# A change to a kernel

A Trainium2 kernel in raw Bass. Each change is traced through the code before it is run; then its result is given, and at the end why.

## The inputs

From the reference program:

~~~python
D_MODEL = 1024
BATCH = 1
SEQ = 1024
DEPTH = 1
CHUNK = 64
Q_BLOCK = 128
MIX_WIDTH = D_MODEL
MLA_HEADS = 4
QK_NOPE_DIM = 128
QK_ROPE_DIM = 64
V_HEAD_DIM = 128
Q_LORA_RANK = 256
KV_LORA_RANK = 128
MLA_WIDTH = MLA_HEADS * V_HEAD_DIM
POOL_WIDTH = MIX_WIDTH - MLA_WIDTH
POOL_WINDOWS = (2, 4, 8, 16)
POOL_GROUPS = len(POOL_WINDOWS)
POOL_GROUP_DIM = POOL_WIDTH // POOL_GROUPS
IN_COLS = Q_LORA_RANK + KV_LORA_RANK + QK_ROPE_DIM + POOL_WIDTH
D_FF = ((8 * D_MODEL + 3 * 256 - 1) // (3 * 256)) * 256
ROPE_THETA = 10000.0
EPS = 1e-6
SM_SCALE = (QK_NOPE_DIM + QK_ROPE_DIM) ** -0.5
N_MOD = 6
kernel_name = "hybrid_mla_pool_adaln_block"
_drawn_inputs = setup_inputs
def setup_inputs(seed: int = 0) -> dict:
    key = jax.random.key(seed)
    ks = jax.random.split(key, 24)
    f32 = jnp.float32
    nrm = lambda k, shape, s: jax.random.normal(k, shape, f32) * s
    gain = lambda k, shape: 1.0 + 0.05 * jax.random.normal(k, shape, f32)
    x = jax.random.normal(ks[0], (BATCH, SEQ, D_MODEL), f32)
    c = jax.random.normal(ks[1], (BATCH, D_MODEL), f32)
    offset = jax.random.randint(ks[2], (BATCH, 1), 0, 8192, dtype=jnp.int32)
    positions = offset + jnp.arange(SEQ, dtype=jnp.int32)[None, :]
    return {
        "x": x,
        "c": c,
        "positions": positions,
        "w_ada": nrm(ks[3], (DEPTH, D_MODEL, N_MOD * D_MODEL), 0.5 * D_MODEL ** -0.5),
        "b_ada": nrm(ks[4], (DEPTH, N_MOD * D_MODEL), 0.02),
        "g_mix": gain(ks[5], (DEPTH, D_MODEL)),
        "w_in": nrm(ks[6], (DEPTH, D_MODEL, IN_COLS), D_MODEL ** -0.5),
        "g_q": gain(ks[7], (DEPTH, Q_LORA_RANK)),
        "g_kv": gain(ks[8], (DEPTH, KV_LORA_RANK)),
        "w_uq": nrm(ks[9], (DEPTH, Q_LORA_RANK, MLA_HEADS, QK_NOPE_DIM + QK_ROPE_DIM), Q_LORA_RANK ** -0.5),
        "w_uk": nrm(ks[10], (DEPTH, KV_LORA_RANK, MLA_HEADS, QK_NOPE_DIM), KV_LORA_RANK ** -0.5),
        "w_uv": nrm(ks[11], (DEPTH, KV_LORA_RANK, MLA_HEADS, V_HEAD_DIM), KV_LORA_RANK ** -0.5),
        "w_pool": nrm(ks[12], (DEPTH, POOL_GROUPS, POOL_GROUP_DIM, POOL_GROUP_DIM), POOL_GROUP_DIM ** -0.5),
        "pool_scale": gain(ks[13], (DEPTH, POOL_WIDTH)),
        "w_o": nrm(ks[14], (DEPTH, MIX_WIDTH, D_MODEL), MIX_WIDTH ** -0.5),
        "g_ffn": gain(ks[15], (DEPTH, D_MODEL)),
        "w_gate": nrm(ks[16], (DEPTH, D_MODEL, D_FF), D_MODEL ** -0.5),
        "w_up": nrm(ks[17], (DEPTH, D_MODEL, D_FF), D_MODEL ** -0.5),
        "w_down": nrm(ks[18], (DEPTH, D_FF, D_MODEL), D_FF ** -0.5),
        "g_final": gain(ks[19], (D_MODEL,)),
    }
def setup_inputs(seed=0):
    import zlib
    import numpy as np
    out = dict(_drawn_inputs(seed))
    spreads = {}
    factors = {'g_mix': 5.294,
     'g_q': 8.0,
     'g_kv': 8.0,
     'w_uk': 2.846,
     'pool_scale': 5.703,
     'g_ffn': 3.862}
    for name, (base, spread) in spreads.items():
        noise = np.random.default_rng([zlib.crc32(name.encode()), seed]).standard_normal(out[name].shape)
        drawn = base * np.exp(spread * noise) if base else spread * noise
        out[name] = __import__('jax').numpy.asarray(drawn.astype(out[name].dtype))
    for name, factor in factors.items():
        out[name] = (out[name] * factor).astype(out[name].dtype)
    return out
~~~

## The kernel

This version passes the check below. Parts that the changes do not touch are left out, as marked.

~~~python
from contextlib import ExitStack
import numpy as np
import concourse.bass as bass
from concourse import mybir
ALU = mybir.AluOpType
ACT = mybir.ActivationFunctionType
AX = mybir.AxisListType
F32 = mybir.dt.float32
F32R = mybir.dt.float32r
BF16 = mybir.dt.bfloat16
I32 = mybir.dt.int32
P = 128
SEQ = 1024
D = 1024
KT = D // P
NT = SEQ // P
HALF = 512
HEADS = 4
# ... lines 19 to 30 left out
FT = DFF // P
NC = FT // 2
# ... lines 33 to 35 left out
HI, LO = 0, 1
PASSES = ((HI, LO), (HI, HI), (LO, HI))
# ... lines 38 to 50 left out
def hybrid_block(nc, x, c, positions, w_ada, b_ada, g_mix, w_in, g_q, g_kv, w_uq, w_uk, w_uv,
# ... lines 52 to 56 left out
    def at(name, kb, shape, dt=F32):
        return nc.alloc_sbuf_tensor_at(name, shape, dt, offset=base + int(kb * KB))
    def sem(name):
        return enter(nc.semaphore(name))
    X = at("X", 0, [P, NT, D])
# ... lines 62 to 70 left out
    HT = at("HT", 32, [P, 2, KT, SEQ], F32R)
    HTf = at("HTf", 64, [P, KT, SEQ])
# ... lines 73 to 96 left out
    OL = at("OL", 172, [P, 2, HALF], F32R)
# ... lines 98 to 102 left out
    GKV = at("GKV", 195, [P, LAT])
    ROWS = at("ROWS", 195.5, [P, P])
    ANG = at("ANG", 176, [P, NT, RH])
    TURN = at("TURN", 177, [P, NT, RH])
# ... lines 107 to 116 stand in the diff
    ACTS = at("ACTS", 96, [P, 4, 2, SEQ], F32R)
    WGU = at("WGU", 128, [P, 2, 2, 2, KT, P], F32R)
    WGUraw = at("WGUraw", 128, [P, 2, 2, 2, KT, P])
    WD = at("WD", 160, [P, 2, 2, D], F32R)
# ... lines 121 to 123 left out
    HID = at("HID", 176, [P, 2, HALF])
# ... lines 125 to 129 left out
    def small(name, n, dt=F32):
        nonlocal o
        t = at(name, o, [P, n], dt)
        o += (4 * n + 31) // 32 * 32 / KB
        return t
    COLS = small("COLS", N_ROWS)
    MOD = small("MOD", 32)
    G1 = small("G1", KT)
    G2 = small("G2", KT)
    CT = small("CT", KT)
    CS = small("CS", KT)
    POSI = small("POSI", NT, I32)
    POSF = small("POSF", NT)
    FREQ = small("FREQ", RH)
    INV = small("INV", 16)
    SS = small("SS", 16)
    VAR = small("VAR", 16)
# ... lines 147 to 152 stand in the diff
    SS2 = small("SS2", NT)
    RS2 = small("RS2", NT)
    SS3 = small("SS3", NT)
    RS3 = small("RS3", NT)
    assert o <= 199.8
    GT1 = at("GT1", 199.8125, [P, D])
    GT2 = at("GT2", 203.8125, [P, D])
    PS = enter(nc.psum_tensor("PS", [P, 8, HALF], F32))
    names = """c_in rows_in pos_in freq_in gq_in gkv_in gt_in wp_in wuv_in wuq_in wuk_in gfin_in out_done
        pool_const  act_silu ang_ready sin_ready trig_ready dve_step pool_step
        ss1 rs1 xn1 t1 gt_zero acc_done sh1_rows sh1_out sh1_sum colsum modcols gt_ready rowsT
        hmod h_hi h_ready wtm_hi wtm_ready tm_done tm_out tm_norm kr_ready ckv_hi ckv_ready
        wu_hi wu_ready u_done u_out windowed pooled lt_T lt_hi lt_lo pool_hi pool_lo wp_hi wp_ready pm_done pm_y pm_hi pm_lo
# ... lines 166 to 172 stand in the diff
    x_in = [sem(f"x_in{t}") for t in range(NT)]
    sc1_in = [sem(f"sc1_in{i}") for i in range(4)]
    sh1_in = [sem(f"sh1_in{i}") for i in range(4)]
# ... lines 176 to 178 left out
    wo_in = [sem(f"wo_in{i}") for i in range(4)]
    wgu_in = [sem(f"wgu_in{i}") for i in range(2)]
    wd_in = sem("wd_in")
    x_d = x.rearrange("b (t p) d -> (b t) p d", p=P)
# ... lines 183 to 188 left out
    wo_d = w_o.rearrange("l (k p) n -> p (l k) n", p=P)
# ... lines 190 to 197 left out
    def ada_source(ch, kh):
        return ada_d[:, 4 * kh:4 * kh + 4, ch * HALF:(ch + 1) * HALF]
    def flat(ap):
        return ap.rearrange("p a b -> p (a b)")
    def tok(t):
        return slice(t * P, (t + 1) * P)
    def half(i):
        return slice(i * HALF, (i + 1) * HALF)
    BLOCKS = list(range(NT - 1, -1, -1))
    UNITS = [(n_, h, j0) for n_ in range(NT) for h in range(HEADS) for j0 in range(0, BLOCKS[n_] + 1, 4)]
    def units(n_, h):
# ... lines 209 to 214 stand in the diff
    def _(sp):
        def load_ada(j):
            buf, s, _ = ada_piece(j)
            if j == 4:
                sp.wait_ge(S["sh1_rows"], 1)
            elif j == 8:
                sp.wait_ge(S["op_done"], NT)
            elif j == 16:
                sp.wait_ge(S["t2"], NT)
# ... lines 224 to 226 left out
        sp.dma_start(CT[:], c.rearrange("b (p t) -> p (b t)", t=KT)).then_inc(S["c_in"], 16)
        def load_sh1(j):
            sp.dma_start(ADAS[:, j], ada_source(j // 2, j % 2)).then_inc(sh1_in[j], 16)
        def load_x(t):
            sp.dma_start(X[:, t, :], x_d[t]).then_inc(x_in[t], 16)
# ... lines 232 to 252 left out
        sp.dma_start(GT1[0:1, :], b_ada[:, 2 * D:3 * D]).then_inc(S["gt_in"], 16)
# ... lines 254 to 270 left out
        sp.dma_start(WUKraw[:], w_uk.rearrange("l c h d -> c (l h) d")).then_inc(S["wuk_in"], 16)
        for i in (2, 3):
            sp.wait_ge(S["u_done"], 2 * (i - 1))
# ... lines 274 to 290 stand in the diff
            sp.dma_start(WGUraw[:, s, LO, 0], gate_d[:, :, bass.ds(f * P, P)]).then_inc(wgu_in[s], 16)
            sp.dma_start(WGUraw[:, s, LO, 1], up_d[:, :, bass.ds(f * P, P)]).then_inc(wgu_in[s], 16)
        def load_wd(i, buf=WDraw):
            sp.dma_start(buf[:], down_d[:, bass.ds(2 * i, 2), :]).then_inc(wd_in, 16)
# ... lines 295 to 307 stand in the diff
                load_wd(i)
        for j in range(16, N_PIECES):
            load_ada(j)
        chunk_loads(0)
        with sp.Fori(0, (NC - 3) // 2) as j:
# ... lines 313 to 319 stand in the diff
            sp.wait_ge(S["fin"], t + 1)
            sp.dma_start(out_d[t], X[:, t, :]).then_inc(S["out_done"], 16)
        sp.wait_ge(S["out_done"], 16 * NT)
    @block.gpsimd
    def _(pool):
        n = 0
        def then(ins):
            nonlocal n
            n += 1
            ins.then_inc(S["pool_step"], 1)
            pool.wait_ge(S["pool_step"], n)
        then(pool.memset(IDENT[:], 0.0))
        then(pool.affine_select(out=IDENT[:], in_=IDENT[:], compare_op=ALU.not_equal, fill=1.0, base=0,
                                pattern=[[-1, P]], channel_multiplier=1))
# ... lines 334 to 342 left out
        for i in range(4):
            pool.wait_ge(wtm_in[i], 16)
            pool.tensor_scalar(flat(WTM[:, HI, 2 * i:2 * i + 2, :]), flat(WTMraw[:, 2 * i:2 * i + 2, :]),
                               1.0, 0.0, ALU.mult, ALU.add).then_inc(S["wtm_hi"], 1)
        for t in range(NT):
            pool.wait_ge(S["hmod"], t + 1)
            pool.tensor_scalar(HT[:, HI, :, tok(t)], HTf[:, :, tok(t)], 1.0, 0.0, ALU.mult, ALU.add).then_inc(S["h_hi"], 1)
        def wu_hi(g):
            pool.wait_ge(wu_in[g % 2], 16 * (g // 2 + 1))
            pool.tensor_scalar(flat(WU[:, g % 2, HI]), flat(WUraw[:, g % 2, LO]), 1.0, 0.0, ALU.mult, ALU.add).then_inc(S["wu_hi"], 1)
# ... lines 353 to 358 left out
        for table, trig in ((0, COS), (1, SIN)):
            for a in range(2):
                ins = pool.tensor_tensor(ropeK[:, table, :, a], keys[:, :, a], trig[:], ALU.mult)
# ... lines 362 to 369 left out
        pool.tensor_scalar(CKV[:, HI], TMO[:, :, QR:QR + LAT], 1.0, 0.0, ALU.mult, ALU.add).then_inc(S["ckv_hi"], 1)
        pool.wait_ge(S["wp_in"], 16)
        pool.tensor_scalar(flat(WP[:, HI]), flat(WPraw[:]), 1.0, 0.0, ALU.mult, ALU.add).then_inc(S["wp_hi"], 1)
        pool.wait_ge(S["wuv_in"], 16)
        pool.tensor_scalar(flat(WUV[:, HI]), flat(WUVraw[:]), 1.0, 0.0, ALU.mult, ALU.add).then_inc(S["wuv_hi"], 1)
        for i, g in enumerate(GORDER):
# ... lines 376 to 385 left out
            pool.tensor_scalar(src[:, PADW:PADW + w], src[:, PADW:PADW + w], float(w), 0.0, ALU.mult, ALU.add).then_inc(S["windowed"], 1)
# ... lines 387 to 389 left out
            if i == 1:
                pool.wait_ge(S["wuq_in"], 16)
                pool.tensor_scalar(WUQ[:, HI].rearrange("p k h d -> p (k h d)"), WUQraw[:].rearrange("p k h d -> p (k h d)"),
                                   1.0, 0.0, ALU.mult, ALU.add).then_inc(S["wuq_hi"], 1)
        def rotate(i, t):
# ... lines 395 to 398 left out
            for table, trig in ((0, COS), (1, SIN)):
                wide = trig[:, t:t + 1, :].rearrange("p (o a) d -> p o a d", o=1).broadcast_to([P, HEADS, 2, RH])
                ins = pool.tensor_tensor(ropeQ[:, table], q, wide, ALU.mult)
            then(ins)
            pool.tensor_tensor(QRD[:, i % 2, :, 0, 0:RH], ropeQ[:, 0, :, 0], ropeQ[:, 1, :, 1], ALU.subtract)
# ... lines 404 to 436 stand in the diff
        def wd_fold(i, buf=WDraw):
            pool.wait_ge(wd_in, 16 * i + 16)
            for r in range(2):
                ins = pool.tensor_tensor(buf[:, r], buf[:, r], GT2[:], ALU.mult)
            ins.then_inc(S["wd_fold"], 1)
        for t in range(NT):
            x_add(NT + t, 1, t)
            if t >= 2:
                h2_hi(t - 2)
        h2_hi(NT - 2)
# ... lines 447 to 454 left out
    def _(act):
        act.wait_ge(S["c_in"], 16)
        act.activation(CS[:], CT[:], ACT.Silu).then_inc(S["act_silu"], 1)
# ... lines 458 to 460 left out
        def squares1(t):
            act.wait_ge(x_in[t], 16)
            act.activation(JUNK[:], X[:, t, :], ACT.Square, accum_out=SS[:, t:t + 1]).then_inc(S["ss1"], 1)
# ... lines 464 to 481 left out
        act.activation(SHROW[0:1], PS[0:1, 4:6, :], ACT.Copy).then_inc(S["sh1_out"], 1)
# ... lines 483 to 492 left out
        def u_out(i):
            g = GORDER[i]
            for hf in range(2):
                act.wait_ge(S["u_done"], 2 * i + hf + 1)
                act.activation(U[:, g, PADW + hf * HALF:PADW + (hf + 1) * HALF], PS[:, hf, :], ACT.Copy).then_inc(S["u_out"], 1)
        def lt_hi(t):
# ... lines 499 to 501 left out
            act.activation(KRT[:, HI, tok(t)], PS[:, b, 3 * P:], ACT.Copy).then_inc(S["lt_hi"], 1)
        def pooled_hi(i):
# ... lines 504 to 506 left out
            act.activation(POOLHI[:, g], U[:, g, PADW:], ACT.Copy).then_inc(S["pool_hi"], 1)
# ... lines 508 to 515 left out
        act.activation(WUK[:, HI].rearrange("p h c -> p (h c)"), PS[:, 4, :], ACT.Copy).then_inc(S["wuk_hi"], 1)
        u_out(3)
        for i, t in enumerate(BLOCKS):
            act.wait_ge(S["qr_done"], i + 1)
            act.activation(QRAW[:, t].rearrange("p h d -> p (h d)"), PS[:, 2 + i % 2, 0:HEADS * ROPE], ACT.Copy).then_inc(S["qr_raw"], 1)
        for i in range(GROUPS):
            pooled_hi(i)
        def pm_y(m):
            g, hf = GORDER[m // 2], m % 2
            act.wait_ge(S["pm_done"], m + 1)
            act.activation(HTf[:, 4 + g, half(hf)], PS[:, m % 2, :], ACT.Copy,
                           scale=COLS[:, ROW_POOL + g:ROW_POOL + g + 1]).then_inc(S["pm_y"], 1)
        def ql_hi(i):
            hf, h = 1 - i // 4, i % 4
            act.wait_ge(S["ql_done"], i + 1)
            act.activation(QLhi[:, h, half(hf)], PS[:, 6 + i % 2, :], ACT.Copy).then_inc(S["ql_hi"], 1)
        def qr_twice(i):
            act.wait_ge(S["qr_rot"], i + 1)
            act.activation(QRD[:, i % 2, :, 1], QRD[:, i % 2, :, 0], ACT.Copy).then_inc(S["qr_dup"], 1)
        for m in range(8):
            pm_y(m)
            if m in (3, 5):
                qr_twice((m - 3) // 2)
        for i, t in enumerate(BLOCKS):
            act.wait_ge(S["qn_done"], i + 1)
            if i >= 2:
                act.wait_ge(S["ql_done"], i - 1)
# ... lines 543 to 548 stand in the diff
                qr_twice(i + 2)
        ql_hi(7)
        def softmax_exp(n_, b, h):
            m = 4 * n_ + h
            act.wait_ge(S["negmax"], m + 1)
            if n_ >= 1:
                act.wait_ge(S["p_T"], units_done(n_ - 1, h))
            sl = 2 * (h % 2)
            act.activation(PR[:, h, 0:(b + 1) * P], flat(PS[:, sl:sl + 2, :])[:, 0:(b + 1) * P], ACT.Exp,
                           scale=SCALE, bias=NEGM[:, m:m + 1], accum_out=SUM[:, m:m + 1]).then_inc(S["exp_done"], 1)
        def turned_hi(n_, h):
            for q, j0, nj in units(n_, h):
                act.wait_ge(S["p_T"], q + 1)
                if h == 0 and n_ >= 1:
                    act.wait_ge(S["pv_done"], n_)
                act.activation(PT[:, HI, j0:j0 + nj, h, :],
                               PS[:, 4 + q % 2, 0:nj * P].rearrange("p (j n) -> p j n", j=nj), ACT.Copy).then_inc(S["pt_hi"], 1)
        def latent_hi(n_):
            act.wait_ge(S["pv_done"], n_ + 1)
            if n_ >= 1:
                act.wait_ge(S["op_done"], n_)
            act.activation(OL[:, HI], PS[:, 6, :], ACT.Copy).then_inc(S["ol_hi"], 1)
        def out_hi(n_):
            act.wait_ge(S["op_done"], n_ + 1)
# ... lines 573 to 598 stand in the diff
                act.wait_ge(S["acc_done"], 16)
            act.activation(JUNK2[:], X[:, t, :], ACT.Square, accum_out=SS2[:, t:t + 1]).then_inc(S["ss2"], 1)
            act.wait_ge(S["ss2"], t + 1)
        def modulate2(t):
            act.wait_ge(S["t2"], t + 1)
            act.wait_ge(S["modcols"], 2)
            for k in range(KT):
                bank = 4 + 2 * (t % 2) + k // 4
                last = act.activation(HTf[:, k, tok(t)], PS[:, bank, (k % 4) * P:(k % 4 + 1) * P], ACT.Identity,
                                      scale=G2[:, k:k + 1], bias=MOD[:, 16 + k:17 + k])
            last.then_inc(S["ev2"], 1)
        def wgu_hi(i, s):
            act.wait_ge(wgu_in[s], 32 * i + 32)
            act.activation(WGU[:, s, HI].rearrange("p a k n -> p (a k n)"),
                           WGUraw[:, s, LO].rearrange("p a k n -> p (a k n)"), ACT.Copy).then_inc(S["wgu_hi"], 1)
        def wd_hi(i, rows=WD, raw=WDraw):
            act.wait_ge(S["wd_fold"], i + 1)
            act.activation(flat(rows[:, HI]), flat(raw[:]), ACT.Copy).then_inc(S["wd_hi"], 1)
        for t in range(NT):
# ... lines 618 to 645 stand in the diff
                chunk_act(2 * j + (1 if par else 2), par)
        chunk_act(NC - 2, (NC - 2) % 2)
        chunk_act(NC - 1, (NC - 1) % 2, more=False)
        wd_hi(NC - 1, WD2, WD2raw)
        for t in range(NT):
            act.wait_ge(S["d_free"], 4 + 16 * (NC - 1) + 2 * t + 2)
            act.activation(JUNK2[:], X[:, t, :], ACT.Square, accum_out=SS3[:, t:t + 1]).then_inc(S["ss3"], 1)
            act.wait_ge(S["ss3"], t + 1)
    @block.vector
    def _(dve):
        n = 0
        def then(ins):
            nonlocal n
            n += 1
            ins.then_inc(S["dve_step"], 1)
            dve.wait_ge(S["dve_step"], n)
        def inverse_root(res, ss, cols, width, done):
            v, r, rt, ri = VAR[:, 0:cols], RS[:, 0:cols], RT[:, 0:cols], RI[:, 0:cols]
# ... lines 664 to 674 stand in the diff
            ins.then_inc(done, 1)
        def accumulate(j):
            buf, s, v = ada_piece(j)
            o_, kh = divmod(j, 2)
            ch = DVE_CHUNKS[o_]
            dve.wait_ge(s, v)
            gate_sum = ch in (4, 5, 10, 11)
            if gate_sum:
                dve.wait_ge(S["gt_in"], 32)
                acc = (GT1 if ch < 6 else GT2)[:, half(ch % 2)]
            else:
                acc = ACC[:, ch % 2]
                if kh == 0 and o_ >= 2:
                    dve.wait_ge(S["colsum"], o_ - 1)
            for t in range(4):
                cs = CS[:, 4 * kh + t:4 * kh + t + 1]
                if not gate_sum and kh == 0 and t == 0:
                    ins = dve.tensor_scalar(acc, buf[:, t, :], cs, None, ALU.mult)
                else:
                    ins = dve.scalar_tensor_tensor(acc, buf[:, t, :], cs, acc, ALU.mult, ALU.add)
                if t < 3:
                    then(ins)
            ins.then_inc(S["acc_done"], 1)
            dve.wait_ge(S["acc_done"], j + 1)
        def xn1(t):
            dve.tensor_scalar(X[:, t, :], X[:, t, :], RS[:, t:t + 1], None, ALU.mult).then_inc(S["xn1"], 1)
        def lo(out_, full, hi, ready):
            dve.tensor_tensor(out_, full, hi.bitcast(F32), ALU.subtract).then_inc(ready, 1)
# ... lines 703 to 710 left out
        for turns in (4096.0, 1.0):
            then(dve.tensor_scalar(TURN[:], ANG[:], float(1 / (2 * np.pi * turns)), ROUND_MAGIC, ALU.mult, ALU.add))
            then(dve.tensor_scalar(TURN[:], TURN[:], -ROUND_MAGIC, None, ALU.add))
            for part in two_pi_parts():
                ins = dve.scalar_tensor_tensor(ANG[:], TURN[:], -part * turns, ANG[:], ALU.mult, ALU.add)
# ... lines 716 to 731 left out
        dve.wait_ge(S["colsum"], 2)
# ... lines 733 to 767 left out
        for t in range(NT):
            ins = dve.scalar_tensor_tensor(TMO[:, t, 0:QR], TMO[:, t, 0:QR], RS[:, t:t + 1], GQ[:], ALU.mult, ALU.mult)
# ... lines 770 to 815 left out
        def pm_lo(m):
            g, hf = GORDER[m // 2], m % 2
            dve.wait_ge(S["pm_hi"], m + 1)
            lo(HT[:, LO, 4 + g, half(hf)], HTf[:, 4 + g, half(hf)], HT[:, HI, 4 + g, half(hf)], S["pm_lo"])
        def ql_lo(i):
            hf, h = 1 - i // 4, i % 4
# ... lines 822 to 833 left out
        def row_max(n_, h):
            m = 4 * n_ + h
            dve.wait_ge(S["s_done"], m + 1)
# ... lines 837 to 839 left out
        def inv_sum(n_, h):
            m, b = 4 * n_ + h, BLOCKS[n_]
            dve.wait_ge(S["exp_done"], m + 1)
# ... lines 843 to 845 left out
        def turned_lo(n_, h):
            for q, j0, nj in units(n_, h):
                dve.wait_ge(S["pt_hi"], q + 1)
                dve.tensor_tensor(PT[:, LO, j0:j0 + nj, h, :],
                                  PS[:, 4 + q % 2, 0:nj * P].rearrange("p (j n) -> p j n", j=nj),
                                  PT[:, HI, j0:j0 + nj, h, :].bitcast(F32), ALU.subtract).then_inc(S["pt_lo"], 1)
        def latent_lo(n_):
            dve.wait_ge(S["ol_hi"], n_ + 1)
            lo(OL[:, LO], PS[:, 6, :], OL[:, HI], S["ol_lo"])
        def out_lo(n_):
            dve.wait_ge(S["y_hi"], n_ + 1)
# ... lines 857 to 900 stand in the diff
                              WGUraw[:, s, LO].rearrange("p a k n -> p (a k n)"),
                              WGU[:, s, HI].bitcast(F32).rearrange("p a k n -> p (a k n)"), ALU.subtract).then_inc(S["wgu_ready"], 1)
        def h2_lo(t):
            dve.wait_ge(S["h2_hi"], t + 1)
            lo(HT[:, LO, :, tok(t)], HTf[:, :, tok(t)], HT[:, HI, :, tok(t)], S["h2_ready"])
        def xn2(t):
            dve.wait_ge(S["ss2"], t + 1)
            inverse_root(RS2[:, t:t + 1], SS2[:, t:t + 1], 1, D, S["rs2"])
            dve.wait_ge(S["rs2"], t + 1)
            if t >= 2:
                dve.wait_ge(S["t2"], t - 1)
            dve.tensor_scalar(XN[:, t % 2], X[:, t, :], RS2[:, t:t + 1], None, ALU.mult).then_inc(S["xn2"], 1)
        for t in range(NT):
            gated(NT + t, 1)
            if t == 0:
                dve.wait_ge(S["colsum"], 8)
                then(dve.tensor_tensor(MOD[:, 16:32], PS[:, 7, 16:32], COLS[:, 24:40], ALU.add))
                dve.scalar_tensor_tensor(G2[:], MOD[:, 24:32], 1.0, COLS[:, ROW_FFN:ROW_FFN + 8],
                                         ALU.add, ALU.mult).then_inc(S["modcols"], 1)
            if t >= 1:
                xn2(t - 1)
            if t >= 2:
                h2_lo(t - 2)
# ... lines 924 to 932 stand in the diff
        def act_lo(m, r, slot, hf):
            dve.wait_ge(S["act_hi"], m + 1)
            lo(ACTS[:, slot, LO, half(hf)], HID[:, r], ACTS[:, slot, HI, half(hf)], S["act_ready"])
        def wd_lo(i, rows=WD, raw=WDraw):
            dve.wait_ge(S["wd_hi"], i + 1)
            lo(flat(rows[:, LO]), flat(raw[:]), flat(rows[:, HI]), S["wd_ready"])
        def add_down(i):
            for m in range(2 * NT):
                t, c_ = divmod(m, 2)
                dve.wait_ge(S["d_bank"], 16 * i + m + 1)
                dve.tensor_tensor(X[:, t, half(c_)], PS[:, 4 + m % 4, :], X[:, t, half(c_)], ALU.add).then_inc(S["d_free"], 1)
        def chunk_dve(i, par, more=True):
# ... lines 945 to 962 stand in the diff
        accumulate(17)
        chunk_dve(0, 0)
        gate(2)
        gate(3)
        dve.sem_inc(S["d_free"], 4)
        with dve.Fori(0, (NC - 3) // 2) as j:
            for par in (1, 0):
                chunk_dve(2 * j + (1 if par else 2), par)
        chunk_dve(NC - 2, (NC - 2) % 2)
        chunk_dve(NC - 1, (NC - 1) % 2, more=False)
        wd_lo(NC - 1, WD2, WD2raw)
        def finish(t0, n_):
# ... lines 975 to 977 left out
            for t in range(t0, t0 + n_):
                if t == t0:
                    dve.wait_ge(S["rs3"], {0: 1, 2: 2, 4: 3, 6: 4, 7: 5}[t])
                dve.scalar_tensor_tensor(X[:, t, :], X[:, t, :], RS3[:, t:t + 1], GT1[:], ALU.mult, ALU.mult).then_inc(S["fin"], 1)
        for m in range(2 * NT):
            t, c_ = divmod(m, 2)
            dve.wait_ge(S["d_bank"], 16 * (NC - 1) + m + 1)
            dve.tensor_tensor(X[:, t, half(c_)], PS[:, 4 + m % 4, :], X[:, t, half(c_)], ALU.add).then_inc(S["d_free"], 1)
# ... lines 986 to 990 left out
    def _(pe):
        def product(ps, terms):
            terms = list(terms)
            for n_, (l, r) in enumerate(terms):
                ins = pe.matmul(ps, l, r, start=(n_ == 0), stop=(n_ == len(terms) - 1))
            return ins
        pe.wait_ge(S["pool_const"], 1)
        def col_sum(o_):
            ch = DVE_CHUNKS[o_]
            pe.wait_ge(S["acc_done"], 2 * o_ + 2)
            if ch in (4, 5, 10, 11):
                gt, bank = (GT1, 6 + ch % 2) if ch < 6 else (GT2, 4 + ch % 2)
                if ch == 4:
                    pe.wait_ge(S["modcols"], 1)
                pe.matmul(PS[:, bank, :], ONES[:], gt[:, half(ch % 2)], start=True, stop=True).then_inc(S["colsum"], 1)
                return
            col = 4 * ch if ch < 4 else 16 + 4 * (ch - 6)
            for j in range(4):
                ins = pe.matmul(PS[:, 7, col + j:col + j + 1], ACC[:, ch % 2, j * P:(j + 1) * P], ONES[:, 0:1], start=True, stop=True)
            ins.then_inc(S["colsum"], 1)
# ... lines 1011 to 1082 left out
        for m in range(2 * GROUPS):
            g, hf = GORDER[m // 2], m % 2
# ... lines 1085 to 1089 left out
        def q_nope(i):
            hf, h = 1 - i // 4, i % 4
# ... lines 1092 to 1097 left out
        def q_latent(i):
# ... lines 1099 to 1104 left out
            product(PS[:, 6 + i % 2, :], [(WUK[:, a, h, :], QN[:, i % 2, b, :]) for a, b in PASSES]).then_inc(S["ql_done"], 1)
# ... lines 1106 to 1120 left out
        def scores(n_, h):
            b = BLOCKS[n_]
            m = 4 * n_ + h
            if m == 0:
                pe.wait_ge(S["ql_lo"], 8)
                pe.wait_ge(S["qr_lo"], NT)
                pe.wait_ge(S["pm_y"], 8)
            if m >= 2:
                pe.wait_ge(S["exp_done"], m - 1)
            for c0 in range(0, b + 1, 4):
                nk = min(4, b + 1 - c0)
                ks = slice(c0 * P, (c0 + nk) * P)
                bank = PS[:, 2 * (h % 2) + c0 // 4, 0:nk * P]
                q = tok(b)
                terms = [(QL[a_][:, h, q], LT[:, 2, b_, ks]) for a_, b_ in PASSES]
                terms += [(QS[:, h, q], KRT[:, a_, ks]) for a_ in (HI, LO)]
                diag = c0 + nk == b + 1
                for z, (l, r) in enumerate(terms):
                    ins = pe.matmul(bank, l, r, start=(z == 0), stop=(z == 4 and not diag))
                if diag:
                    ins = pe.matmul(bank[:, (nk - 1) * P:nk * P], MASKQ[:], MASKK[:], start=False, stop=True)
            ins.then_inc(S["s_done"], 1)
# ... lines 1143 to 1150 left out
        def values(n_):
            b = BLOCKS[n_]
            pe.wait_ge(S["ckv_ready"], 1)
            pe.wait_ge(S["pt_lo"], units_done(n_, HEADS - 1))
            if n_ >= 1:
                pe.wait_ge(S["ol_lo"], n_)
            product(PS[:, 6, :], [(CKV[:, a_, j, :], PT[:, b_, j].rearrange("p h n -> p (h n)"))
                                  for j in range(b + 1) for a_, b_ in PASSES]).then_inc(S["pv_done"], 1)
        def up_values(n_):
            pe.wait_ge(S["wuv_ready"], 1)
            pe.wait_ge(S["ol_lo"], n_ + 1)
            if n_ >= 1:
                pe.wait_ge(S["y_lo"], n_)
            for h in range(HEADS):
# ... lines 1165 to 1193 stand in the diff
            if t >= 2:
                pe.wait_ge(S["ev2"], t - 1)
# ... lines 1196 to 1216 stand in the diff
            pe.wait_ge(S["act_ready"], 4 * i + 4)
            for m in range(2 * NT):
                t, c_ = divmod(m, 2)
# ... lines 1220 to 1239 stand in the diff
            for par in (1, 0):
                chunk_pe(2 * j + (1 if par else 2), par)
        chunk_pe(NC - 2, (NC - 2) % 2)
        chunk_pe(NC - 1, (NC - 1) % 2)
        down(NC - 1, (NC - 1) % 2, WD2)
# ... lines 1245 to 1263 left out
~~~

## The check

Each version is built for the chip and then run in the instruction-level simulator with its race detector on. The run must end, and the outputs must be finite and agree with the reference within bounds. A version can fail by a data race, a semaphore race, a deadlock, NaN or inf, wrong values, a read of memory that it has not written, or a refusal by the build. The simulator fills memory that was never written with NaN and refuses most reads of bytes that still belong to an earlier tile.

## Change 1, to the kernel above

~~~diff
--- before.py
+++ after.py
@@ -107,10 +107,18 @@
     SHALF = at("SHALF", 178, [P, NT, RH])
     SQUART = at("SQUART", 179, [P, NT, RH])
     SHROW = at("SHROW", 180, [P, 2, HALF])
-    WOlo = [at("WOlo0", 140, [P, KT, HALF], F32R), at("WOlo1", 112, [P, KT, HALF], F32R)]
-    WOraw = [at("WOraw0", 140, [P, KT, HALF]), at("WOraw1", 112, [P, KT, HALF])]
-    WOhi = [at("WOhi0", 156, [P, KT, HALF], F32R), at("WOhi1", 96, [P, KT, HALF], F32R)]
-    MIX = at("MIX", 176, [P, 2, HALF])
+    QH0 = at("QH0", 124, [P, HEADS, 2, HALF], F32R)
+    QL0 = at("QL0", 156, [P, HEADS, 2, HALF], F32R)
+    WO0lo = at("WO0lo", 140, [P, KT, HALF], F32R)
+    WO0raw = at("WO0raw", 140, [P, KT, HALF])
+    WO1hi = at("WO1hi", 96, [P, KT, HALF], F32R)
+    WO1_KB = [112 + 2 * k for k in range(6)] + [124, 160]
+    WO1lo = [at(f"WO1lo{k}", kb, [P, HALF], F32R) for k, kb in enumerate(WO1_KB)]
+    WO1raw = [at(f"WO1raw{k}", kb, [P, HALF]) for k, kb in enumerate(WO1_KB)]
+    WOhi = [[(QH0, QL0)[k // 4][:, k % 4, 1, :] for k in range(KT)], [WO1hi[:, k, :] for k in range(KT)]]
+    WOlo = [[WO0lo[:, k, :] for k in range(KT)], [WO1lo[k][:] for k in range(KT)]]
+    WOraw = [[WO0raw[:, k, :] for k in range(KT)], [WO1raw[k][:] for k in range(KT)]]
+    MIX = [at("MIX0", 164, [P, HALF]), at("MIX1", 168, [P, HALF])]
     JUNK2 = at("JUNK2", 180, [P, SEQ])
     XN = at("XN", 184, [P, 2, D])
     ADA2 = at("ADA2", 180, [P, 2, 4, HALF])
@@ -147,6 +155,7 @@
     RS = small("RS", 16)
     RT = small("RT", 16)
     RI = small("RI", 16, I32)
+    VHALF = small("VHALF", 1)
     NEGM = small("NEGM", 32)
     SUM = small("SUM", 32)
     RSUM = small("RSUM", 32)
@@ -166,7 +175,7 @@
         wuq_hi wuq_ready wukT wuk_hi wuk_ready wuv_hi wuv_ready
         qr_done qr_raw qr_rot qr_dup qr_T qr_hi qr_lo qn_done qn_hi qn_lo ql_done ql_hi ql_lo
         s_done negmax exp_done p_norm p_T pt_hi pt_lo pv_done ol_hi ol_lo op_done y_hi y_lo
-        wo_hi wo_hi_odd wo_ready mix_done mix_gated x_new ss2 rs2 xn2 t2 ev2 h2_hi h2_ready
+        wo_hi wo_ready mix_done mix_gated x_new ss2 rs2 xn2 t2 ev2 h2_hi h2_ready
         wgu_hi wgu_ready wd_fold wd_hi wd_ready gu_half silu hid act_hi act_ready
         d_bank d_free ss3 rs3 fin""".split()
     S = {n: sem(n) for n in names}
@@ -209,6 +218,12 @@
         return [(q, j0, min(4, BLOCKS[n_] + 1 - j0)) for q, (a, b, j0) in enumerate(UNITS) if (a, b) == (n_, h)]
     def units_done(n_, h):
         return units(n_, h)[-1][0] + 1
+    def steps(n_):
+        if n_ == 0:
+            return [("S", h) for h in range(HEADS)]
+        if BLOCKS[n_ - 1] >= 4:
+            return [(what, h) for h in range(HEADS) for what in "TS"]
+        return [("T", 0), ("T", 1), ("S", 0), ("T", 2), ("T", 3), ("S", 1), ("S", 2), ("S", 3)]
     GORDER = list(range(GROUPS - 1, -1, -1))
     block = enter(nc.Block())
     @block.sync
@@ -274,17 +289,15 @@
             load_wu(i)
         sp.wait_ge(S["ql_done"], 8)
         for i in range(4):
-            sp.dma_start(WOraw[0][:, 2 * i:2 * i + 2, :], wo_d[:, 2 * i:2 * i + 2, half(0)]).then_inc(wo_in[i], 16)
-        sp.wait_ge(S["pv_done"], NT)
-        for t in range(4):
-            sp.dma_start(X[:, t, :], x_d[t]).then_inc(x_in[t], 16)
+            sp.dma_start(WO0raw[:, 2 * i:2 * i + 2, :], wo_d[:, 2 * i:2 * i + 2, half(0)]).then_inc(wo_in[i], 16)
+        for n_, tiles in ((4, (7, 6, 3, 2)), (NT, (5, 4, 1, 0))):
+            sp.wait_ge(S["pv_done"], n_)
+            for t in tiles:
+                load_x(t)
         load_ada(8)
         load_ada(9)
-        sp.wait_ge(S["wo_ready"], KT)
-        for i in range(4):
-            sp.dma_start(WOraw[1][:, 2 * i:2 * i + 2, :], wo_d[:, 2 * i:2 * i + 2, half(1)]).then_inc(wo_in[i], 16)
-        for t in range(4, NT):
-            sp.dma_start(X[:, t, :], x_d[t]).then_inc(x_in[t], 16)
+        for k in range(KT):
+            sp.dma_start(WOraw[1][k], wo_d[:, k, half(1)]).then_inc(wo_in[k % 4], 16)
         for j in range(10, 16):
             load_ada(j)
         def load_wgu(f, s):
@@ -295,13 +308,12 @@
         sp.wait_ge(S["mix_done"], NT)
         load_wgu(0, 0)
         load_wgu(1, 1)
-        sp.wait_ge(S["colsum"], 8)
+        sp.wait_ge(S["x_new"], 2 * NT)
         load_wd(0)
-        sp.wait_ge(S["x_new"], 2 * NT)
         sp.dma_start(GT1[:], g_final.partition_broadcast(P)).then_inc(S["gfin_in"], 16)
         def chunk_loads(i):
             for s in range(2):
-                sp.wait_ge(S["gu_half"], 4 * i + 2 * s + 2)
+                sp.wait_ge(S["gu_half"], 4 * i + s + 3)
                 load_wgu(2 * i + 2 + s, s)
             if not isinstance(i, int) or i > 0:
                 sp.wait_ge(S["d_bank"], 16 * i)
@@ -313,7 +325,7 @@
             for par in (1, 0):
                 chunk_loads(2 * j + (1 if par else 2))
         chunk_loads(NC - 2)
-        sp.wait_ge(S["gu_half"], 4 * (NC - 1) + 2)
+        sp.wait_ge(S["gu_half"], 4 * (NC - 1) + 3)
         sp.wait_ge(S["wd_fold"], NC - 1)
         load_wd(NC - 1, WD2raw)
         for t in range(NT):
@@ -404,33 +416,22 @@
             pool.tensor_tensor(QRD[:, i % 2, :, 0, RH:ROPE], ropeQ[:, 1, :, 0], ropeQ[:, 0, :, 1],
                                ALU.add).then_inc(S["qr_rot"], 1)
             pool.wait_ge(S["qr_rot"], i + 1)
-        pm = 0
-        def pm_hi():
-            nonlocal pm
-            g, hf = GORDER[pm // 2], pm % 2
-            pm += 1
-            pool.wait_ge(S["pm_y"], pm)
-            pool.tensor_scalar(HT[:, HI, 4 + g, half(hf)], HTf[:, 4 + g, half(hf)], 1.0, 0.0, ALU.mult, ALU.add).then_inc(S["pm_hi"], 1)
         for i, t in enumerate(BLOCKS):
-            pm_hi()
             rotate(i, t)
-        pool.wait_ge(S["s_done"], 4 * NT)
-        for i in range(4):
-            pool.wait_ge(wo_in[i], 16)
-            pool.tensor_scalar(WOhi[0][:, 2 * i, :], WOraw[0][:, 2 * i, :], 1.0, 0.0, ALU.mult, ALU.add).then_inc(S["wo_hi"], 1)
+        pool.wait_ge(S["s_done"], 4 * 4)
+        for k in range(KT):
+            if k % 2 == 0:
+                pool.wait_ge(wo_in[k // 2], 16)
+            pool.tensor_scalar(WOhi[0][k], WOraw[0][k], 1.0, 0.0, ALU.mult, ALU.add).then_inc(S["wo_hi"], 1)
+            pool.wait_ge(S["wo_hi"], k + 1)
+            pool.tensor_tensor(WOlo[0][k], WOraw[0][k], WOhi[0][k].bitcast(F32), ALU.subtract).then_inc(S["wo_ready"], 1)
         def x_add(m, c_, t):
             pool.wait_ge(S["mix_gated"], m + 1)
             if c_ == 0:
                 pool.wait_ge(x_in[t], 32)
-            pool.tensor_tensor(X[:, t, half(c_)], X[:, t, half(c_)], MIX[:, m % 2], ALU.add).then_inc(S["x_new"], 1)
-        for t in range(NT):
-            x_add(t, 0, t)
-            if t == 1:
-                pool.wait_ge(S["op_done"], NT)
-            if t >= 1 and t % 2 == 1:
-                i = t // 2
-                pool.wait_ge(wo_in[i], 32)
-                pool.tensor_scalar(WOhi[1][:, 2 * i, :], WOraw[1][:, 2 * i, :], 1.0, 0.0, ALU.mult, ALU.add).then_inc(S["wo_hi"], 1)
+            pool.tensor_tensor(X[:, t, half(c_)], X[:, t, half(c_)], MIX[m % 2][:], ALU.add).then_inc(S["x_new"], 1)
+        for m, t in enumerate(BLOCKS):
+            x_add(m, 0, t)
         def h2_hi(t):
             pool.wait_ge(S["ev2"], t + 1)
             pool.tensor_scalar(HT[:, HI, :, tok(t)], HTf[:, :, tok(t)], 1.0, 0.0, ALU.mult, ALU.add).then_inc(S["h2_hi"], 1)
@@ -543,6 +544,9 @@
             act.activation(QN[:, i % 2, HI], PS[:, 4 + i % 2, :], ACT.Copy).then_inc(S["qn_hi"], 1)
             if i >= 1:
                 ql_hi(i - 1)
+            g, hf = GORDER[i // 2], i % 2
+            act.wait_ge(S["pm_y"], 8)
+            act.activation(HT[:, HI, 4 + g, half(hf)], HTf[:, 4 + g, half(hf)], ACT.Copy).then_inc(S["pm_hi"], 1)
             act.wait_ge(S["qr_T"], i + 1)
             act.activation(QS[:, :, tok(t)], PS[:, 2 + i % 2, :].rearrange("p (h n) -> p h n", h=HEADS), ACT.Copy).then_inc(S["qr_hi"], 1)
             if i < NT - 2:
@@ -573,26 +577,24 @@
             act.activation(HT[:, HI, 0:HEADS, tok(BLOCKS[n_])], PS[:, 7, :].rearrange("p (h n) -> p h n", h=HEADS),
                            ACT.Copy).then_inc(S["y_hi"], 1)
         for n_, b in enumerate(BLOCKS):
-            for h in range(HEADS):
-                if n_ >= 1:
+            for what, h in steps(n_):
+                if what == "T":
                     turned_hi(n_ - 1, h)
-                softmax_exp(n_, b, h)
-                if n_ >= 2 and h == 1:
-                    out_hi(n_ - 2)
+                else:
+                    softmax_exp(n_, b, h)
+            if n_ >= 2:
+                out_hi(n_ - 2)
             if n_ >= 1:
                 latent_hi(n_ - 1)
-        out_hi(NT - 2)
         for h in range(HEADS):
             turned_hi(NT - 1, h)
+        out_hi(NT - 2)
         latent_hi(NT - 1)
-        for i in range(4):
-            act.wait_ge(wo_in[i], 16)
-            act.activation(WOhi[0][:, 2 * i + 1, :], WOraw[0][:, 2 * i + 1, :], ACT.Copy).then_inc(S["wo_hi_odd"], 1)
         out_hi(NT - 1)
         act.wait_ge(S["op_done"], NT)
-        for i in range(4):
-            act.wait_ge(wo_in[i], 32)
-            act.activation(WOhi[1][:, 2 * i + 1, :], WOraw[1][:, 2 * i + 1, :], ACT.Copy).then_inc(S["wo_hi_odd"], 1)
+        for k in range(KT):
+            act.wait_ge(wo_in[k % 4], 32 + 16 * (k // 4))
+            act.activation(WOhi[1][k], WOraw[1][k], ACT.Copy).then_inc(S["wo_hi"], 1)
         def squares2(t):
             act.wait_ge(S["x_new"], NT + t + 1)
             if t == 0:
@@ -618,28 +620,28 @@
             squares2(t)
             if t >= 2:
                 modulate2(t - 2)
-            if t == 4:
-                wgu_hi(0, 0)
+            if t in (4, 6):
+                wgu_hi(0, t // 2 - 2)
         modulate2(NT - 2)
         modulate2(NT - 1)
-        wgu_hi(0, 1)
         def chunk_act(i, par, more=True):
             first = isinstance(i, int) and i == 0
             if not first:
                 wgu_hi(i, 1)
-            for s in range(2):
-                for hf in range(2):
-                    m = 4 * i + 2 * s + hf
+            for hf in range(2):
+                for s in range(2):
+                    m = 4 * i + 2 * hf + s
                     act.wait_ge(S["gu_half"], m + 1)
                     if not isinstance(m, int) or m >= 2:
                         act.wait_ge(S["act_ready"], m - 1)
-                    act.activation(HID[:, hf], PS[:, 2 * hf, :], ACT.Silu).then_inc(S["silu"], 1)
+                    act.activation(HID[:, s], PS[:, 2 * s, :], ACT.Silu).then_inc(S["silu"], 1)
                     act.wait_ge(S["hid"], m + 1)
-                    act.activation(ACTS[:, 2 * par + s, HI, half(hf)], HID[:, hf], ACT.Copy).then_inc(S["act_hi"], 1)
-                    if s == 1 and hf == 0 and not first:
-                        wd_hi(i - 1)
-                if s == 0 and more:
-                    wgu_hi(i + 1, 0)
+                    act.activation(ACTS[:, 2 * par + s, HI, half(hf)], HID[:, s], ACT.Copy).then_inc(S["act_hi"], 1)
+                    if hf == 1 and s == 0:
+                        if not first:
+                            wd_hi(i - 1)
+            if more:
+                wgu_hi(i + 1, 0)
         chunk_act(0, 0)
         with act.Fori(0, (NC - 3) // 2) as j:
             for par in (1, 0):
@@ -664,11 +666,16 @@
             if res is not None:
                 r = res
             then(dve.tensor_scalar(v, ss, 1.0 / width, EPS, ALU.mult, ALU.add))
+            if cols == 1:
+                dve.tensor_scalar(VHALF[:], v, -0.5, None, ALU.mult)
             then(dve.tensor_scalar(ri, v.bitcast(I32), 1, None, ALU.logical_shift_right))
             then(dve.tensor_scalar(r.bitcast(I32), ri, -1.0, RSQRT_MAGIC, ALU.mult, ALU.add))
             for step in range(3):
-                then(dve.tensor_tensor(rt, r, r, ALU.mult))
-                then(dve.scalar_tensor_tensor(rt, rt, -0.5, v, ALU.mult, ALU.mult))
+                if cols == 1:
+                    then(dve.tensor_scalar(rt, r, r, VHALF[:], ALU.mult, ALU.mult))
+                else:
+                    then(dve.tensor_tensor(rt, r, r, ALU.mult))
+                    then(dve.scalar_tensor_tensor(rt, rt, -0.5, v, ALU.mult, ALU.mult))
                 ins = dve.scalar_tensor_tensor(r, rt, 1.5, r, ALU.add, ALU.mult)
                 if step < 2:
                     then(ins)
@@ -857,44 +864,40 @@
             t = tok(BLOCKS[n_])
             lo(HT[:, LO, 0:HEADS, t], PS[:, 7, :].rearrange("p (h n) -> p h n", h=HEADS), HT[:, HI, 0:HEADS, t], S["y_lo"])
         for n_ in range(NT):
-            for h in range(HEADS):
-                if n_ >= 1:
+            for what, h in steps(n_):
+                if what == "T":
                     turned_lo(n_ - 1, h)
+                    continue
                 row_max(n_, h)
-                if n_ >= 2 and h == 2:
-                    out_lo(n_ - 2)
                 if h >= 1:
                     inv_sum(n_, h - 1)
+            if n_ >= 2:
+                out_lo(n_ - 2)
             inv_sum(n_, HEADS - 1)
             if n_ >= 1:
                 latent_lo(n_ - 1)
-        out_lo(NT - 2)
         for h in range(HEADS):
             turned_lo(NT - 1, h)
+        out_lo(NT - 2)
         latent_lo(NT - 1)
-        def wo_lo(c_, k):
-            i, odd = divmod(k, 2)
-            if odd:
-                dve.wait_ge(S["wo_hi_odd"], 4 * c_ + i + 1)
-            else:
-                dve.wait_ge(S["wo_hi"], 4 * c_ + i + 1)
-            lo(WOlo[c_][:, k, :], WOraw[c_][:, k, :], WOhi[c_][:, k, :], S["wo_ready"])
-        for k in range(KT):
-            wo_lo(0, k)
-        out_lo(NT - 1)
+        def wo_lo(k):
+            dve.wait_ge(S["wo_hi"], KT + k + 1)
+            lo(WOlo[1][k], WOraw[1][k], WOhi[1][k], S["wo_ready"])
         def gated(m, c_):
             dve.wait_ge(S["mix_done"], m + 1)
             if m >= 2:
                 dve.wait_ge(S["x_new"], m - 1)
-            dve.tensor_tensor(MIX[:, m % 2], PS[:, m % 4, :], GT1[:, half(c_)], ALU.mult).then_inc(S["mix_gated"], 1)
-        for t in range(NT):
-            gated(t, 0)
-            accumulate(8 + t)
-            if t in (2, 4, 6):
-                for k in (t - 2, t - 1):
-                    wo_lo(1, k)
-        wo_lo(1, 6)
-        wo_lo(1, 7)
+            dve.tensor_tensor(MIX[m % 2][:], PS[:, m % 4, :], GT1[:, half(c_)], ALU.mult).then_inc(S["mix_gated"], 1)
+        for m in range(NT):
+            gated(m, 0)
+            if m == 0:
+                out_lo(NT - 1)
+            else:
+                accumulate(7 + m)
+            if m >= 4:
+                wo_lo(2 * m - 8)
+                wo_lo(2 * m - 7)
+        accumulate(15)
         def wgu_lo(i, s):
             dve.wait_ge(S["wgu_hi"], 2 * i + s + 1)
             dve.tensor_tensor(WGU[:, s, LO].rearrange("p a k n -> p (a k n)"),
@@ -924,9 +927,9 @@
             if t == 5:
                 wgu_lo(0, 0)
         xn2(NT - 1)
+        wgu_lo(0, 1)
         h2_lo(NT - 2)
         h2_lo(NT - 1)
-        wgu_lo(0, 1)
         def hid(m, r):
             dve.wait_ge(S["silu"], m + 1)
             dve.tensor_tensor(HID[:, r], HID[:, r], PS[:, 2 * r + 1, :], ALU.mult).then_inc(S["hid"], 1)
@@ -945,18 +948,18 @@
             first = isinstance(i, int) and i == 0
             if not first:
                 wgu_lo(i, 1)
-            for s in range(2):
-                for hf in range(2):
-                    m = 4 * i + 2 * s + hf
-                    hid(m, hf)
-                    act_lo(m, hf, 2 * par + s, hf)
-                    if s == 1 and hf == 0 and not first:
+            for hf in range(2):
+                for s in range(2):
+                    m = 4 * i + 2 * hf + s
+                    hid(m, s)
+                    act_lo(m, s, 2 * par + s, hf)
+                    if hf == 1 and s == 0 and not first:
                         wd_lo(i - 1)
                     if first and m == 0:
                         accumulate(18)
                         accumulate(19)
-                if s == 0 and more:
-                    wgu_lo(i + 1, 0)
+            if more:
+                wgu_lo(i + 1, 0)
             if not first:
                 add_down(i - 1)
         accumulate(16)
@@ -1165,29 +1168,29 @@
                 ins = product(PS[:, 7, h * P:(h + 1) * P], [(WUV[:, a_, h, :], OL[:, b_, h * P:(h + 1) * P]) for a_, b_ in PASSES])
             ins.then_inc(S["op_done"], 1)
         for n_ in range(NT):
-            for h in range(HEADS):
-                if n_ >= 1:
+            for what, h in steps(n_):
+                if what == "T":
                     turn_p(n_ - 1, h)
-                scores(n_, h)
-                if n_ >= 2 and h == 1:
-                    up_values(n_ - 2)
+                else:
+                    scores(n_, h)
+            if n_ >= 2:
+                up_values(n_ - 2)
             if n_ >= 1:
                 values(n_ - 1)
-        up_values(NT - 2)
         for h in range(HEADS):
             turn_p(NT - 1, h)
-        values(NT - 1)
-        up_values(NT - 1)
         def mix(m):
-            c_, t = divmod(m, NT)
+            c_, t = (0, BLOCKS[m]) if m < NT else (1, m - NT)
+            if c_ == 0:
+                pe.wait_ge(S["y_lo"], m + 1)
             if m == 0:
-                pe.wait_ge(S["y_lo"], NT)
                 pe.wait_ge(S["pm_lo"], 8)
+                pe.wait_ge(S["exp_done"], 4 * NT)
             pe.wait_ge(S["wo_ready"], KT * (c_ + 1))
             if m >= 4:
                 pe.wait_ge(S["mix_gated"], m - 3)
             W = {HI: WOhi[c_], LO: WOlo[c_]}
-            product(PS[:, m % 4, :], [(HT[:, a_, k, tok(t)], W[b_][:, k, :]) for k in range(KT) for a_, b_ in PASSES]
+            product(PS[:, m % 4, :], [(HT[:, a_, k, tok(t)], W[b_][k]) for k in range(KT) for a_, b_ in PASSES]
                     ).then_inc(S["mix_done"], 1)
         def turn_x(t):
             pe.wait_ge(S["xn2"], t + 1)
@@ -1196,21 +1199,26 @@
             for k in range(KT):
                 ins = pe.transpose(PS[:, 4 + 2 * (t % 2) + k // 4, (k % 4) * P:(k % 4 + 1) * P], XN[:, t % 2, k * P:(k + 1) * P], IDENT[:])
             ins.then_inc(S["t2"], 1)
-        for m in range(2 * NT):
+        mix(0)
+        up_values(NT - 2)
+        values(NT - 1)
+        mix(1)
+        up_values(NT - 1)
+        for m in range(2, 2 * NT):
             mix(m)
-            if m in (3, 5, 7, 8):
-                col_sum({3: 4, 5: 5, 7: 6, 8: 7}[m])
+            if m in (4, 6, 7, 8):
+                col_sum({4: 4, 6: 5, 7: 6, 8: 7}[m])
             if m >= NT + 2:
                 turn_x(m - NT - 2)
         def gate_up(i, s, hf, first=False):
             if hf == 0:
                 pe.wait_ge(S["wgu_ready"], 2 * i + s + 1)
-            m = 4 * i + 2 * s + hf
+            m = 4 * i + 2 * hf + s
             if not first:
                 pe.wait_ge(S["hid"], m - 1)
             for a in range(2):
-                ins = product(PS[:, 2 * hf + a, :], [(WGU[:, s, w_, a, k, :], HT[:, h_, k, half(hf)])
-                                                     for k in range(KT) for w_, h_ in PASSES])
+                ins = product(PS[:, 2 * s + a, :], [(WGU[:, s, w_, a, k, :], HT[:, h_, k, half(hf)])
+                                                    for k in range(KT) for w_, h_ in PASSES])
             ins.then_inc(S["gu_half"], 1)
         def down(i, par, rows=WD):
             pe.wait_ge(S["wd_ready"], i + 1)
@@ -1220,20 +1228,19 @@
                 pe.wait_ge(S["d_free"], 16 * i + m + 1)
                 product(PS[:, 4 + m % 4, :], [(ACTS[:, 2 * par + s, a_, tok(t)], rows[:, b_, s, half(c_)])
                                               for s in range(2) for a_, b_ in PASSES]).then_inc(S["d_bank"], 1)
-        pe.wait_ge(S["mix_gated"], 2 * NT)
         pe.wait_ge(S["h2_ready"], 4)
-        gate_up(0, 0, 0, first=True)
-        turn_x(NT - 2)
-        turn_x(NT - 1)
+        for s in range(2):
+            pe.wait_ge(S["mix_gated"], 2 * NT - 2 + 2 * s)
+            gate_up(0, s, 0, first=True)
+            turn_x(NT - 2 + s)
         pe.wait_ge(S["h2_ready"], NT)
-        gate_up(0, 0, 1, first=True)
-        for hf in range(2):
-            gate_up(0, 1, hf)
+        for s in range(2):
+            gate_up(0, s, 1)
         col_sum(8)
         col_sum(9)
         def chunk_pe(i, par):
-            for s in range(2):
-                for hf in range(2):
+            for hf in range(2):
+                for s in range(2):
                     gate_up(i, s, hf)
             down(i - 1, 1 - par)
         with pe.Fori(0, (NC - 3) // 2) as j:
~~~

### Trace

1. Inventory, in diff order.
- Buffers: `WO0*`, `WO1*` and `WOhi/WOlo/WOraw` become views at 96-172 KB; `MIX` splits to 164 and 168; `VHALF` is new.
- `wo_hi_odd` goes. `steps(n_)` gives the S/T order.
- sync: X reloads in two groups; WO1 as eight DMAs on `wo_in[k % 4]`; `load_wd(0)` and `gu_half` waits change.
- gpsimd: `pm_hi` leaves; it makes both parts of WO half 0; `x_add` follows BLOCKS.
- scalar: `pm_hi` arrives; WO1 hi parts; gate/up order becomes hf outside s.
- vector: `VHALF` in `inverse_root`; `wo_lo` for half 1 only; `gated`/`accumulate` are re-interleaved.
- tensor: `mix(0)` and `mix(1)` move among the tail values; banks of `gate_up` become `2 * s + a`.

2. Does WO half 0 overwrite live q latents? `QH0[:, h, 1]` covers 126-128, 130-132, 134-136 and 138-140; `QL0[:, h, 1]` covers 158-160 up to 170-172. The declarations of the q latents are left out; the shapes suggest the upper 512 tokens. Pool waits `s_done` >= 16, that is blocks 7 to 4 scored, and later scores use `tok(b)` with b <= 3. The high write is followed by `pool.wait_ge(S["wo_hi"], k + 1)` before the subtraction, so the Q7 ordering warning is met too.

3. MIX0 at 164-166 and MIX1 at 168-170 are first-half holes of `QL0`. Could a score still read them? `mix(0)` waits `exp_done` >= 32 and `gated(0)` waits `mix_done` >= 1, which settles it. WO1 pieces 6 and 7 take 124-126 and 160-162, disjoint from MIX and from WO half 0. Their loads follow `load_ada(8)`, which waits `op_done` >= 8.

4. X reload. PT's declaration is left out; at 32 KiB it would hold 2 KiB per (part, j). Tiles 7, 6, 3, 2 are 24-32 and 8-16 KB, fitting j >= 4 of both parts. `pv_done` >= 4 means blocks 7..4 are consumed; later blocks use j <= 3. `x_in[t]` was 16 long before, so 32 is unambiguous.

5. Attention order. n_=0 is S0..S3; n_=1..4 alternate T,S; n_=5..7 use T0 T1 S0 T2 T3 S1 S2 S3. Tensor, scalar and vector follow the same list. For n_=5, `softmax_exp` on head 0 waits for the old head 0 transposes, already issued. Values of n_-1 wait `pt_lo`, all T having been issued. `up_values(n_-2)` needs `ol_lo` n_-1, produced at the end of the preceding round. No cycle shows.

6. Tail: `mix(0)`, `up_values(6)`, `values(7)`, `mix(1)`, `up_values(7)`. `mix(0)` needs `y_lo` 1 and `wo_ready` 8, both reachable from earlier work. Vector runs `latent_lo(7)`, `gated(0)`, `out_lo(7)`; the last needs `op_done` 8, which follows `mix(1)`, which needs only `y_lo` 2. That order is live. `mix(7)` waits `y_lo` 8.

7. `wo_hi` and `wo_ready` now have two producers each. Can scalar's WO1 increments mix with pool's? Scalar waits `op_done` >= 8, reached after `mix(0)`, which waited for pool's `wo_ready` 8. Pool's eight increments therefore come first, and vector's waits at 9 to 16 have one meaning.

8. `wo_in` for half 1. The producer is `for k in range(KT): sp.dma_start(WOraw[1][k], ...).then_inc(wo_in[k % 4], 16)`, with no wait inside. `wo_in[0]` stands at 16 from half 0. k=0 raises it to 32, and k=4 to 48. Both can be in flight together. The consumer waits `32 + 16 * (k // 4)`: for k=0, 32.
Does 32 prove that piece 0 landed? The Trainium skill's DMA page says that up to 16 engines finish separately and that completion is not FIFO per issuing engine; two DMAs in flight on one semaphore can fill each other's count. Ten increments of k=0 and six of k=4 reach 32 with piece 0 incomplete. `act.activation(WOhi[1][k], WOraw[1][k]...)` would then read bytes still being written. The same holds for `wo_in[1..3]` with pieces 5, 6, 7. No line between issue k=0 and issue k=4 consumes the first wait. The old version loaded four pieces, one per semaphore, so its wait for 32 had one source.

9. Are other shared counts similar? `wgu_in[s]` takes two DMAs, but waits for the full 32 of the pair. `gt_in` is likewise waited at 32. `x_in` is one reload per tile. Only `wo_in` waits at an intermediate total.

10. `inverse_root`: `VHALF` is written after VAR's completion wait; two tracked vector instructions stand before its use, so the strict FIFO queue and their completion waits cover the stale pointer scalar hazard. Both pointer scalars are F32. The result r*r*(-0.5v) is the old formula up to rounding. `VHALF` adds 32 bytes; the start of `o` and `N_ROWS` are left out, and growth is small.

11. `pm_hi` on scalar: it waits `pm_y` >= 8, all issued before the loop on that queue. The order of `pm_lo` on vector is left out; nothing printed closes a cycle.

12. Accumulations: `col_sum(4)` after `mix(4)` needs `acc_done` 10, supplied at m=2. `accumulate(12)` at m=5 can need `colsum` 5, supplied after `mix(4)`. `mix(8)` needs `wo_ready` 16, given by `wo_lo(7)` at m=7, before `accumulate(15)`. All are reachable.

13. Gate/up. m = 4i + 2hf + s, banks 2s and 2s+1. The first two units wait `mix_gated` 14 and 16, matching mixes 12..15 in banks 0..3. The next two are not `first` and wait `hid` 1 and 2. A middle chunk i=5: slot 0's last read is m=22, count 23 = 4*5+0+3, as the loader waits; slot 1 waits 24. For the last chunk, `4 * (NC - 1) + 3` again ends slot 0. `wgu_ready` 2 follows `xn2(7)`, which needs `t2` 6, met by `turn_x(5)`. The WGU loads at 136-144 and 152-160 follow `mix_done` 8, after WO half 0's last read, and avoid WO1.

14. Weighing: layout, order and bank moves hold on the printed lines. The single fault is step 8, a wait for 32 that increments of two unordered DMAs can meet. Functionally the values may come out right if the DMAs happen to finish in order, but what the check meets first is the semaphore race. The forecast is that the detector reports `wo_in`; the remaining doubt is whether it treats DMAs of one queue as ordered.

Verdict before the run: it fails with a semaphore race (chance of passing: 35 in 100).

### Result

The version failed with a semaphore race.

~~~text
SemaphoreRace: Activation (I-1253) waits for semaphore $245 wo_in0 >= 32, which can be met by SP (I-239) (incremented it to 32) and also by SP (I-243) (incremented it to 48): on hardware the wait may pass after either.
~~~

## Trying a fix

Step 8 found this fault: Activation's wait `wo_in0 >= 32` is the k=0 wait, and SP's I-239 and I-243 are pieces 0 and 4, raising the count to 32 and 48. Both are in flight on one semaphore, so the wait must cover their full total.

~~~diff
--- before.py
+++ after.py
@@ -594,5 +594,5 @@
         act.wait_ge(S["op_done"], NT)
         for k in range(KT):
-            act.wait_ge(wo_in[k % 4], 32 + 16 * (k // 4))
+            act.wait_ge(wo_in[k % 4], 48)
             act.activation(WOhi[1][k], WOraw[1][k], ACT.Copy).then_inc(S["wo_hi"], 1)
         def squares2(t):
~~~

Each `wo_in` gets 16 from half 0 and 32 from its two half 1 pieces, so 48 needs every increment, whatever their order. The other three pairs are covered too. Both DMAs are issued without waiting for scalar, so no cycle appears, and no semaphore or byte is added. The remaining risk is a second fault in the attention tail, `VHALF` or gate/up parts, which the printed lines do not show. Chance of passing: 83 in 100.

The patched version passed the check.

The pass confirms that a wait for both pieces removes the race, and the check found no second fault behind it; the patched version was not run on a chip. It cures the fault, giving up the overlap of piece k's copy with the load of its partner. "Issued without waiting for scalar" is false as worded: the sync queue first waits `op_done` >= `NT`, which rests on scalar's earlier copies, though not on these.

## Why change 1 failed

The Trainium skill's DMA page supplies the rule: a DMA runs on up to 16 engines that finish separately and each add to the semaphore, so with pieces 0 and 4 in flight on `wo_in[0]`, a count of 32 does not show that either has landed. On a chip, `act.activation(WOhi[1][k], WOraw[1][k], ACT.Copy)` could read stale bytes; the wrong output itself was not run. In the first kernel each `wo_in[i]` carried one half-1 DMA, so 32 was its full total.

The trace in hindsight. The trace's forecast was right, and step 8 decided it, with a correct 10 + 6 example.

Step 9 is false in "Only `wo_in` waits at an intermediate total": `wu_in` is waited at `16 * (g // 2 + 1)` and `wd_in` at `16 * i + 16`, also below their final totals. `wgu_in` at `32 * i + 32` and the first wait on `x_in` at 16 are intermediate too. Each `wgu_in` reload after the first pair follows a `gu_half` wait for the last read of its slot, and the `x_in` reloads follow `pv_done`, long after the first loads were consumed. For `wu_in` the printed wait on `u_done` precedes the reload; for `wd_in` each later load follows a printed wait, on `d_bank` >= `16 * i` or on `wd_fold` >= `NC - 1`, so the load before it has already been consumed.

Step 6 is false in "needs only `y_lo` 2": `mix(1)` also waits `wo_ready` 8, already met by `mix(0)`.

Steps 2, 4, 10 and 11 leaned on left-out lines, step 4 on a guessed PT layout. The patched version's pass supports those layouts and orders, in the simulator alone. The doubt in step 14 is settled: the detector does not treat the completion increments of two DMAs of one queue as ordered.

To carry over. When several DMAs increment one semaphore, list those that can be in flight together. Check that the first consumer waits for the sum of all of them, or that each DMA its wait does not count is issued only after that wait has passed or after the counted DMAs have completed. Issue order on one queue does not give completion order.
